# A change to a kernel

A Trainium2 kernel in Tile. Each change is traced through the code before it is run; then its result is given, and at the end why.

## The inputs

From the reference program:

~~~python
D_MODEL = 1024
BATCH = 1
SEQ = 512
DEPTH = 2
DEC_BATCH = 1
DEC_SEQ = 32
PAST_LEN = 512
CHUNK = 64
N_EVEN = (DEPTH + 1) // 2
N_ODD = DEPTH // 2
MIX_WIDTH = D_MODEL
SB_WIDTH = MIX_WIDTH // 2
SB_HEAD_DIM = 64
N_SB_HEADS = SB_WIDTH // SB_HEAD_DIM
SB_SCALE = SB_HEAD_DIM ** -0.5
Q_BLOCK = 128
D_RNN = MIX_WIDTH // 2
N_LRU_BLOCKS = 8
LRU_BLOCK = D_RNN // N_LRU_BLOCKS
CONV_W = 4
LRU_C = 8.0
IN_WIDTH = 3 * SB_WIDTH + 2 * D_RNN
POOL_WINDOWS = (2, 4, 8, 16)
N_POOL_GROUPS = len(POOL_WINDOWS)
POOL_GROUP = D_MODEL // N_POOL_GROUPS
POOL_BUF = max(POOL_WINDOWS) - 1
D_FF = -(-8 * D_MODEL // (3 * 256)) * 256
EPS = 1e-6
kernel_name = "stickbreak_rglru_pool_streaming_step"
_drawn_inputs = setup_inputs
def setup_inputs(seed: int = 0) -> dict:
    key = jax.random.key(seed)
    ks = jax.random.split(key, 32)
    def nrm(k, shape, scale=1.0):
        return jax.random.normal(k, shape, jnp.float32) * scale
    a0 = jax.random.uniform(ks[14], (N_EVEN, D_RNN), jnp.float32, minval=0.9, maxval=0.999) ** (1.0 / LRU_C)
    return {
        "x_prompt": nrm(ks[0], (BATCH, SEQ, D_MODEL)),
        "x_sample": nrm(ks[1], (DEC_BATCH, DEC_SEQ, D_MODEL)),
        "cache_sb_k": nrm(ks[2], (N_EVEN, DEC_BATCH, PAST_LEN, N_SB_HEADS, SB_HEAD_DIM)),
        "cache_sb_v": nrm(ks[3], (N_EVEN, DEC_BATCH, PAST_LEN, N_SB_HEADS, SB_HEAD_DIM)),
        "state_lru_h": nrm(ks[4], (N_EVEN, DEC_BATCH, D_RNN), 0.5),
        "state_lru_conv": nrm(ks[5], (N_EVEN, DEC_BATCH, CONV_W - 1, D_RNN)),
        "state_pool": nrm(ks[6], (N_ODD, DEC_BATCH, POOL_BUF, D_MODEL)),
        "hyb_w_in": nrm(ks[7], (N_EVEN, D_MODEL, IN_WIDTH), D_MODEL ** -0.5),
        "hyb_conv_w": nrm(ks[8], (N_EVEN, CONV_W, D_RNN), CONV_W ** -0.5),
        "hyb_conv_b": nrm(ks[9], (N_EVEN, D_RNN), 0.01),
        "hyb_rg_w": nrm(ks[10], (N_EVEN, N_LRU_BLOCKS, LRU_BLOCK, LRU_BLOCK), LRU_BLOCK ** -0.5),
        "hyb_rg_b": nrm(ks[11], (N_EVEN, D_RNN), 0.01),
        "hyb_ig_w": nrm(ks[12], (N_EVEN, N_LRU_BLOCKS, LRU_BLOCK, LRU_BLOCK), LRU_BLOCK ** -0.5),
        "hyb_ig_b": nrm(ks[13], (N_EVEN, D_RNN), 0.01),
        "hyb_lambda": jnp.log(a0) - jnp.log1p(-a0),
        "hyb_w_out": nrm(ks[15], (N_EVEN, MIX_WIDTH, D_MODEL), MIX_WIDTH ** -0.5),
        "pool_w": nrm(ks[16], (N_ODD, N_POOL_GROUPS, POOL_GROUP, POOL_GROUP), POOL_GROUP ** -0.5),
        "pool_scale": 1.0 + nrm(ks[17], (N_ODD, D_MODEL), 0.1),
        "norm_mix": 1.0 + nrm(ks[18], (DEPTH, D_MODEL), 0.1),
        "norm_ffn": 1.0 + nrm(ks[19], (DEPTH, D_MODEL), 0.1),
        "ffn_gate": nrm(ks[20], (DEPTH, D_MODEL, D_FF), D_MODEL ** -0.5),
        "ffn_up": nrm(ks[21], (DEPTH, D_MODEL, D_FF), D_MODEL ** -0.5),
        "ffn_down": nrm(ks[22], (DEPTH, D_FF, D_MODEL), D_FF ** -0.5),
        "norm_final": 1.0 + nrm(ks[23], (D_MODEL,), 0.1),
    }
def setup_inputs(seed=0):
    import zlib
    import numpy as np
    out = dict(_drawn_inputs(seed))
    spreads = {}
    factors = {'hyb_rg_b': 8.0, 'hyb_ig_b': 8.0}
    for name, (base, spread) in spreads.items():
        noise = np.random.default_rng([zlib.crc32(name.encode()), seed]).standard_normal(out[name].shape)
        drawn = base * np.exp(spread * noise) if base else spread * noise
        out[name] = __import__('jax').numpy.asarray(drawn.astype(out[name].dtype))
    for name, factor in factors.items():
        out[name] = (out[name] * factor).astype(out[name].dtype)
    return out
~~~

## The kernel

This version passes the check below. Parts that the changes do not touch are left out, as marked.

~~~python
import math
from contextlib import ExitStack
import concourse.bass as bass
import concourse.tile as tile
from concourse import mybir
from concourse.masks import make_identity
from concourse._compat import with_exitstack
F32 = mybir.dt.float32
F32R = mybir.dt.float32r
AF = mybir.ActivationFunctionType
ALU = mybir.AluOpType
P = 128
NS, NP = 32, 512
T = NS + NP
HN = T // 2
HALVES = ((0, slice(0, HN)), (1, slice(HN, T)))
LAST = (slice(0, NS + 256), slice(NS + 256, T))
# ... lines 18 to 26 left out
def kernel_body(
    ctx: ExitStack,
    tc: tile.TileContext,
    x_prompt, x_sample, cache_k, cache_v, st_h, st_conv, st_pool,
    w_in, conv_w, conv_b, rg_w, rg_b, ig_w, ig_b, lam, w_out,
    pool_w, pool_scale, norm_mix, norm_ffn, ffn_gate, ffn_up, ffn_down, norm_final,
    y_p, y_s, k_p, v_p, h_p, c_p, pl_p, k_s, v_s, h_s, c_s, pl_s,
):
    nc = tc.nc
    ve, ac, gp, pe = nc.vector, nc.scalar, nc.gpsimd, nc.tensor
# ... lines 37 to 44 stand in the diff
    lg, lp = opened("lp", "left")
    sl = ctx.enter_context(tc.tile_pool(name="sl", bufs=1, side="right"))
    hg, hp = opened("hp", "right")
    wg, wp = opened("wp", "right", 3)
    uid = [0]
    def nm(s):
        uid[0] += 1
        return f"{s}_{uid[0]}"
    def accp():
        return pacc.tile([P, 2, 512], F32, tag="acc", name=nm("acc"))
    def small(t="sm"):
        return psm.tile([P, 512], F32, tag=t, name=nm(t))
# ... lines 57 to 66 left out
    def phase(table):
        ins = ac.preload_act_table_set(table).ins
# ... lines 69 to 71 left out
    def act(*a, **k):
        i = ac.activation(*a, **k).ins
        for p in phases[0]:
            tc.add_manual_dep(i, p.name, nosync, reason="table")
        phases[1].append(i)
    W0 = w_in[0]
    xin = []
    for t in range(4):
        xt = scr(("sA", "sA", "sA", "sB", "sB")[t])
        nc.sync.dma_start(xt, x_prompt[0, P * t : P * (t + 1), :])
        xin.append(xt)
# ... lines 83 to 85 left out
    ac.dma_start(gvec, norm_mix[0].rearrange("(k p) -> k p", p=P))
# ... lines 87 to 110 left out
    for j in range(4):
        gp.affine_select(m01[32 * j : 32 * j + 32], m01[32 * j : 32 * j + 32], pattern=[[-1, NS]],
                         compare_op=ALU.is_gt, fill=0.0, base=0, channel_multiplier=1)
    mone = cst.tile([P, NS], F32, name="mone")
    gp.tensor_scalar(mone, m01, -1.0, 1.0, op0=ALU.mult, op1=ALU.add)
    cols0 = cst.tile([P, KD], F32, name="cols0")
    pc = small()
    pe.transpose(pc[:, :KD], gvec, ident[:KD, :KD])
    ve.tensor_copy(cols0, pc[:, :KD])
    cols = cst.tile([P, 96], F32, name="cols")
    col = lambda i: cols[:, i : i + 1] if i >= KD else cols0[:, i : i + 1]
    def load_w(src, nk):
        raw = wp.tile([P, 8, P], F32, tag="raw", name=nm("raw"))
        nc.sync.dma_start(raw[:, :nk], src.rearrange("(k p) m -> p k m", p=P))
        hi = wp.tile([P, 8, P], F32R, tag="whi", name=nm("whi"))
        ac.activation(hi[:, :nk], raw[:, :nk], AF.Copy)
        lo = wp.tile([P, 8, P], F32R, tag="wlo", name=nm("wlo"))
        ve.tensor_tensor(lo[:, :nk], raw[:, :nk], hi[:, :nk].bitcast(F32), op=ALU.subtract)
        return hi, lo
    def mm3(ps, w, wi, xh, xl, first, last, parts):
        wh, wl = w
        seq = [(wh, xh), (wh, xl), (wl, xh)]
        for j, (a, b) in enumerate(seq):
            for h, s in parts:
                pe.matmul(ps[:, h, : s.stop - s.start], lhsT=a[:, wi, :], rhs=b[:, s],
                          start=first and j == 0, stop=last and j == 2)
    def gemm_steps(ps, src, xh, xl, order=None, parts=HALVES):
        n = src.shape[0] // P
        step = 8 if n == 8 else n // 2
        w = [None]
        def one(pos, j, i):
            if j == 0:
                w[0] = load_w(src[pos * P : (pos + step) * P, :], step)
            mm3(ps, w[0], i, xh[pos + i], xl[pos + i], pos + j == 0, pos + j == n - 1, parts)
        return [lambda a=(pos, j, i): one(*a)
                for pos in range(0, n, step) for j, i in enumerate(order or range(step))]
# ... lines 147 to 149 left out
    x = big.tile([P, KD, T], F32, name="x")
    def finish_rs(ss, parts):
        rt = s2.tile([P, 8], F32, tag="rt", name=nm("rt"), bufs=1)
# ... lines 153 to 156 left out
    def spread(r, rt, ts):
        pb = small(), small()
        for t, s in enumerate(ts):
            n = s.stop - s.start
            o = pb[0][:, P * t : P * t + n] if t < 4 else pb[1][:, :n]
            pe.transpose(o, rt[:n, t : t + 1].to_broadcast([n, P]), ident[:n, :n])
        ac.activation(r[:, ts[0].start : ts[3].stop], pb[0], AF.Copy)
        ac.activation(r[:, ts[4]], pb[1][:, : ts[4].stop - ts[4].start], AF.Copy)
    class Norm:
        def __init__(self, gcol):
            self.gcol = gcol
            self.xh, self.xl = [], []
            self.acc = s2.tile([P, T + NS], F32, tag="nacc", name=nm("nacc"), bufs=1)[:, :T]
        def square(self, k):
            if k == 0:
                ac.activation(self.acc, x[:, k], AF.Square)
            else:
                t = s2.tile([P, T + NS], F32, tag="nsq", name=nm("nsq"), bufs=1)[:, :T]
                ac.activation(t, x[:, k], AF.Square)
                ve.tensor_add(self.acc, self.acc, t)
        def tiles(self, k):
            return [lp.tile([P, T], F32R, tag=f"x{p}{k}", name=nm("x" + p)) for p in "hl"]
        def split(self, k, f=None):
            g = col(self.gcol + k)
            h, l = self.tiles(k)
            (f or ac.activation)(h, x[:, k], AF.Copy, scale=g)
            ve.scalar_tensor_tensor(l, x[:, k], g, h.bitcast(F32), op0=ALU.mult, op1=ALU.subtract)
            self.xh.append(h)
            self.xl.append(l)
        def add(self, k):
            self.split(k)
            self.square(k)
        def rs_tok(self, parts):
            phase("sqrt_and_others")
            pr = small()
            sl = []
            for r0, c, a in parts:
                o = (slice(r0, r0 + a.shape[1]), c, c + 1)
                pe.matmul(pr[o[0], c : c + 1], lhsT=a, rhs=ones[:, 0:1], start=True, stop=True)
                sl.append(o)
            return finish_rs(pr, [(slice(0, P), 0, 4)] + sl[4:])
        def rs(self):
            r = self.r = s2.tile([P, T], F32, tag="rs", name=nm("rs"), bufs=1)
            ts = [slice(P * t, min(T, P * (t + 1))) for t in range(5)]
            rt = self.rs_tok([(0, t, self.acc[:, s]) for t, s in enumerate(ts)])
            spread(r, rt, ts)
    class Norm2(Norm):
        def tiles(self, k):
            b = fb(k, "xs")
            return rr(b[:, :T]), rr(b[:, T:])
    class Forms(Norm):
        names = ("b11", "n1", "n2", "b21", "t3", "t4", "b22")
        def __init__(self, gcol, t0):
            super().__init__(gcol)
            self.f, self.d, self.t0 = {}, {}, t0
        def tmp(self, i):
            b = hp.tile([P, T], F32, tag=f"h{'hl'[i % 2]}{self.t0 + i // 2}", name=nm("tmp"))
            return b[:, :HN], b[:, HN:]
        def form(self, n):
            if n not in self.f:
                i = 2 * self.names.index(n)
                if i == 12:
                    b = fb(12, n)
                    b = b[:, :1088], b[:, 1088:]
                else:
                    b = fb(i, n), fb(i + 1, n)
                self.f[n] = [rr(t).rearrange("p (k c) -> p k c", k=4) for t in b]
            return self.f[n]
        def put(self, n, j, src, scale=None):
            h, l = [t[:, j] for t in self.form(n)]
            if scale is None:
                ac.activation(h, src, AF.Copy)
                ve.tensor_tensor(l, src, h.bitcast(F32), op=ALU.subtract)
            else:
                ac.activation(h, src, AF.Copy, scale=scale)
                ve.scalar_tensor_tensor(l, src, scale, h.bitcast(F32), op0=ALU.mult, op1=ALU.subtract)
        def add(self, k):
            j, g = k % 4, col(self.gcol + k)
            x0, x1 = x[:, k, :HN], x[:, k, HN:]
            if k < 4:
# ... lines 237 to 239 left out
                self.put("b11", j, x0, g)
                ve.tensor_tensor(d, x0, x1, op=ALU.subtract)
                self.put("n1", j, d, g)
            else:
                d, g0 = self.d[j], col(self.gcol + j)
                (t, q), (r, _) = self.tmp(2 + 2 * (j % 3)), self.tmp(3 + 2 * (j % 3))
                ac.activation(t, x1, AF.Copy, scale=g)
                ve.scalar_tensor_tensor(q, d, g0, t, op0=ALU.mult, op1=ALU.add)
                self.put("n2", j, q, -1.0)
                self.put("b21", j, x0, g)
                ve.scalar_tensor_tensor(r, x[:, j, HN:], g0, t, op0=ALU.mult, op1=ALU.subtract)
                self.put("t3", j, r, -1.0)
                ve.scalar_tensor_tensor(q, x0, g, q, op0=ALU.mult, op1=ALU.subtract)
                self.put("t4", j, q, -1.0)
                self.put("b22", j, t)
            self.square(k)
    warm = accp()
# ... lines 257 to 259 left out
    for t in range(4):
        for h in range(2):
            px = small(("sm", "z")[h])
# ... lines 263 to 265 left out
    pxs = small()
# ... lines 267 to 269 left out
    for k in range(KD):
        n0.split(k, act)
    pc = small()
    pe.transpose(pc[:, :96], vec, ident[:96, :96])
    ve.tensor_copy(cols, pc[:, :96])
    junk = scr("sB")
    ss = cst.tile([P, 8], F32, name="ss")
    for t in range(4):
        ac.activation(junk, xin[t], AF.Square, accum_out=ss[:, t : t + 1])
# ... lines 279 to 299 left out
    ve.tensor_scalar(ly, lq_, 2.0, None, op0=ALU.add)
# ... lines 301 to 309 left out
    ve.scalar_tensor_tensor(sp, lq_, 2.0, ly2, op0=ALU.mult, op1=ALU.add)
# ... lines 311 to 313 left out
    ve.tensor_scalar(sp2, sp, 2.0, None, op0=ALU.mult)
# ... lines 315 to 318 left out
    for c in range(4):
# ... lines 320 to 327 left out
        Y = scr("sB")
# ... lines 329 to 377 left out
    def cached_k(p):
        pk = small()
# ... lines 380 to 383 left out
        ac.activation(kc, pk, AF.Copy)
        kcT.append(kc)
    mh = [hp.tile([P, T], F32R, tag=f"hh{p}", name=nm("mh")) for p in range(4)]
    ml = [hp.tile([P, T], F32R, tag=f"hl{p}", name=nm("ml")) for p in range(4)]
# ... lines 388 to 390 left out
    def stick(w, f):
        n = w.shape[1]
        r = f[:, ::-1]
        ve.tensor_tensor_scan(r, r, r, 1.0, op0=ALU.mult, op1=ALU.min)
        ve.tensor_mul(w[:, : n - 1], w[:, : n - 1], f[:, 1:n])
    def unit_z(p, i):
        N = P * (i + 1)
        wt, ft = scr("sA"), scr("sB")
        for r in range(2):
            s = slice(64 * r, 64 * r + 64)
            zp = small("z")
# ... lines 402 to 410 left out
            for t, fill in ((f, 1.0), (w, 0.0)):
                gp.affine_select(t[:, N - P :], t[:, N - P :], pattern=[[-1, P]], compare_op=ALU.is_gt, fill=fill,
# ... lines 413 to 415 left out
    def unit_t(p, i, r):
        N = P * (i + 1)
        pw = small()
# ... lines 419 to 421 left out
        ac.activation(wt[:, :N], pw[:, :N], AF.Copy)
        wts[p, i, r] = wt
    def unit_o(p, i):
        po = small()
# ... lines 426 to 430 left out
        ac.activation(mh[p][:, d], po[:, :P], AF.Copy)
        ve.tensor_tensor(ml[p][:, d], po[:, :P], mh[p][:, d].bitcast(F32), op=ALU.subtract)
    wts = {}
    def k_tok(p):
        pk = small()
# ... lines 436 to 438 left out
        ac.activation(ko, pk, AF.Copy)
        nc.sync.dma_start(k_p[0, 0].rearrange("(t p) h d -> p t (h d)", p=P)[:, :, P * p : P * (p + 1)],
                          ko.rearrange("p (t c) -> p t c", t=4))
    def k_smp(p):
        pk = small()
        pe.transpose(pk[:NS, :P], kT[p][:, 0:NS], ident)
        ks = big.tile([P, 512], F32, tag="ko", name=nm("ks"))
        ac.activation(ks[:NS, :P], pk[:NS, :P], AF.Copy)
        nc.sync.dma_start(k_s[0, 0].rearrange("t h d -> t (h d)")[:, P * p : P * (p + 1)], ks[:NS, :P])
    def v_tok(p):
        pk = small()
        for t in range(4):
            pe.transpose(pk[:, P * t : P * (t + 1)], vT[p][:, NS + P * t : NS + P * (t + 1)], ident)
        ac.activation(vtm[:, :, P * p : P * (p + 1)], pk.rearrange("p (t c) -> p t c", t=4), AF.Copy)
    def v_smp(p):
        pk = small()
        pe.transpose(pk[:NS, :P], vT[p][:, 0:NS], ident)
        ac.activation(vsm[:, P * p : P * (p + 1)], pk[:NS, :P], AF.Copy)
    vT = []
    parts = {}
    def split_in(name, p, t):
        i = 4 if name == "q" else 6
        h = hp.tile([P, 512], F32R, tag=f"hh{i}", name=nm(name + "h"))
        l = hp.tile([P, 512], F32R, tag=f"hh{i + 1}", name=nm(name + "l"))
        ac.activation(h, t[:, NS:T], AF.Copy)
        ve.tensor_tensor(l, t[:, NS:T], h.bitcast(F32), op=ALU.subtract)
        parts[name, p] = h, l
    def qkv(p):
        pq, pk, pv = accp, accp, accp
        def q_out(ps):
            q = hp.tile([P, T], F32, tag=f"hh{8 + p}", name=nm("q"))
            ve.scalar_tensor_tensor(half(q[:, :T]), ps[:, :, :HN], DH ** -0.5, rsv, op0=ALU.mult, op1=ALU.mult)
            qT.append(q)
            split_in("q", p, q)
        def k_out(ps):
            k = hp.tile([P, T], F32, tag=f"hl{8 + p}", name=nm("k"))
            ve.tensor_mul(half(k[:, :T]), ps[:, :, :HN], rsv)
            kT.append(k)
            split_in("k", p, k)
        def v_out(ps):
            v = s2.tile([P, T], F32, tag=("nacc", "nsq")[p % 2], name=nm("v"), bufs=1)
            ve.tensor_mul(half(v[:, :T]), ps[:, :, :HN], rsv)
            vT.append(v)
        return [f for j, out in enumerate((q_out, k_out, v_out))
                for f in steps(W0[:, 512 * j + P * p : 512 * j + P * (p + 1)], n0.xh, n0.xl, out)]
    def steps(src, xh, xl, out, **k):
        ps = []
        def first(f):
            ps.append(accp())
            fs.extend(gemm_steps(ps[0], src, xh, xl, **k))
        fs = []
        def go(j):
            if j == 0:
                first(None)
            fs[j]()
            if j == KD - 1:
                out(ps[0])
        return [lambda j=j: go(j) for j in range(KD)]
# ... lines 497 to 499 left out
    at = big.tile([P, P], F32, tag="at", name="at")
    def sample_z(r):
        s = slice(64 * r, 64 * r + 64)
        zp, zq = small("z"), small("z")
# ... lines 504 to 508 left out
        z, f = [scr(t)[:, :T] for t in ("sA", "sB")]
        for t, sg in ((f, -1.0), (z, 1.0)):
            act(t[:, 0:512], zp, AF.Sigmoid, scale=sg)
            act(t[:, 512:T], zq[:, :NS], AF.Sigmoid, scale=sg)
        ve.tensor_tensor(f[:, 512:T], f[:, 512:T], mone, op=ALU.max)
        ve.tensor_mul(z[:, 512:T], z[:, 512:T], m01)
        stick(z, f)
        wts["s", r] = z
    def sample_t(r, new):
        z = wts["s", r]
        pw = small()
        wt = s2.tile([P, 512], F32, tag="wt", name=nm("wt"))
        if new:
            pe.transpose(pw[:NS, :P], z[:, 512:T], ident)
            ac.activation(wt[:NS, :P], pw[:NS, :P], AF.Copy)
        else:
            for j in range(4):
                pe.transpose(pw[:, P * j : P * (j + 1)], z[:, P * j : P * (j + 1)], ident)
            ac.activation(wt, pw, AF.Copy)
        wts["s", r, new] = wt
    def sample_o(r):
        wt, wn = wts["s", r, 0], wts["s", r, 1]
        po = small()
# ... lines 532 to 536 left out
        for p in range(4):
            o = slice(32 * p, 32 * p + 32)
            ve.tensor_copy(at[o, 64 * r : 64 * r + 64], po[o, 64 * p : 64 * p + 64])
    def sample_out():
        pt = small()
        pe.transpose(pt[:, :P], at, ident)
        for p in range(4):
            ac.activation(mh[p][:, 0:NS], pt[:, NS * p : NS * (p + 1)], AF.Copy)
        for p in range(4):
            ve.tensor_tensor(ml[p][:, 0:NS], pt[:, NS * p : NS * (p + 1)], mh[p][:, 0:NS].bitcast(F32), op=ALU.subtract)
    def gate(c):
        def out(ps):
            g = hp.tile([P, T], F32, tag=f"hh{4 + c}", name=nm("G"))
            ve.tensor_mul(half(g), ps[:, :, :HN], rsv)
            t = s2.tile([P, T], F32, tag=("nacc", "nsq")[c % 2], name=nm("gt"), bufs=1)
            ac.activation(t, g, AF.Square, scale=0.044715 ** 0.5)
            ve.scalar_tensor_tensor(t, t, 1.0, g, op0=ALU.add, op1=ALU.mult)
            act(t, t, AF.Tanh, scale=(2.0 / math.pi) ** 0.5)
            ve.scalar_tensor_tensor(t, t, 1.0, g, op0=ALU.add, op1=ALU.mult)
            ve.scalar_tensor_tensor(t, t, 0.5, H[c], op0=ALU.mult, op1=ALU.mult)
            h = hp.tile([P, T], F32R, tag=f"hh{4 + c}", name=nm("mh"))
            l = hp.tile([P, T], F32R, tag=f"hl{4 + c}", name=nm("ml"))
            ac.activation(h, t, AF.Copy)
            ve.tensor_tensor(l, t, h.bitcast(F32), op=ALU.subtract)
            mh.append(h)
            ml.append(l)
        return steps(W0[:, 2048 + P * c : 2048 + P * (c + 1)], n0.xh, n0.xl, out)
    def add_x(ps, m):
        ve.tensor_add(half(x[:, m]), half(x[:, m]), ps[:, :, :HN])
    n1 = []
    def mix_out(m):
        def out(ps):
            add_x(ps, m)
            if m > 1:
                n1[0].add(m)
        return steps(w_out[0][:, P * m : P * (m + 1)], mh, ml, out, order=(4, 5, 6, 0, 1, 2, 7, 3))
    main = [f for p in range(4) for f in qkv(p)] + [f for c in range(4) for f in gate(c)]
# ... lines 574 to 581 left out
    free = 0
    for z, t, fs, a in sorted(us, key=lambda u: u[0]):
        t = max(z + 8, t, free)
        free = t + 3
        small_ones += [(z, fs[0], *a), (t, fs[1], *a, 0), (t + 1, fs[1], *a, 1), (free, fs[2], *a)]
    small_ones += [(free + 4, sample_out)]
    small_ones.sort(key=lambda e: e[0])
    with tc.manual_schedule(engines={mybir.EngineType.PE}):
        for n, f in enumerate(main):
            f()
            while small_ones and small_ones[0][0] <= n:
                _, g, *a = small_ones.pop(0)
                g(*a)
    assert not small_ones
    v_out()
    lg.__exit__(None, None, None)
# ... lines 598 to 621 stand in the diff
        def due(self, fp):
            k = (fp - 1) // 2
            fs = [f for f in (4 * k - 2, 4 * k - 1, 4 * k + 1, 4 * k) if f >= 0]
            return fs if fp else [], (0, 1) if fp == PAIRS else (1 - fp % 2,)
        def rows(self, fp):
            fs, hs = self.due(fp)
            for h in hs:
# ... lines 629 to 655 stand in the diff
                    for u, src in enumerate((ffn_gate, ffn_up)):
                        w = src[self.l][512 * kh : 512 * (kh + 1), P * f : P * (f + 1)].rearrange("(k p) m -> p k m", p=P)
                        if b:
# ... lines 659 to 673 stand in the diff
            self.blocks(n("t1"), (f1, 0), (f1, 1))
            self.blocks(n("a11"), (f0, 0))
# ... lines 676 to 737 stand in the diff
                sup.done((a, fp))
# ... lines 739 to 783 stand in the diff
                    (wh, wl), (a, b) = sup.row(f, m // 4), hid[f]
                    for j, (lt, r) in enumerate(((wh, a), (wh, b), (wl, a))):
                        pe.matmul(ps, lhsT=lt[:, c], rhs=r[:, s], start=i == 0 and j == 0,
# ... lines 787 to 800 stand in the diff
                for n, f in enumerate(prods):
# ... lines 802 to 814 stand in the diff
    TS = [(NS, P)] + [(NS + P - 15 + BW * t, P) for t in range(3)] + [(T - NL - 15, NL + 15), (0, NS)]
    bm = hp.tile([P, 4 * BW], F32, name="bm").rearrange("p (g c) -> p g c", g=4)
    bf = hp.tile([P, 512], F32, name="bf").rearrange("p (g c) -> p g c", g=4)
    bl = big.tile([P, 512], F32, tag="ko", name="bl")[:, : 4 * (NL + NS)].rearrange("p (g c) -> p g c", g=4)
    def band(o, win, off):
        n = o.shape[1]
        gp.affine_select(o, o, pattern=[[1, n]], compare_op=ALU.is_ge, fill=0.0, base=off, channel_multiplier=-1)
        gp.affine_select(o, o, pattern=[[-1, n]], compare_op=ALU.is_ge, fill=0.0, base=win - 1 - off, channel_multiplier=1)
# ... lines 823 to 850 left out
    def pool_load():
        wb = fb(8, "pw"), fb(9, "pw")
# ... lines 853 to 857 left out
    hist = big.tile([P, P], F32, tag="at", name="hist")[:, :120].rearrange("p (k t) -> p k t", k=KD)
    ptb = []
    def pool_hist(i):
        pw, hraw = pool["w"], pool["hraw"]
        if not i:
            ph = small()
            pe.transpose(ph[:, :120], hraw[:120, :P], ident[:120, :120])
            ve.tensor_copy(hist, ph[:, :120].rearrange("p (t k) -> p k t", k=KD))
            ptb.append(slot("pts"))
        phh = small()
# ... lines 868 to 870 left out
        ac.activation(ptb[0][32:47, 512 * i : 512 * (i + 1)], phh[32:47], AF.Copy)
    pwl = []
    n2 = []
    def after0(m, *_):
        if m == 0:
            n2.append(Norm2(8))
            pool["h"] = rr(fb(12, "pwh")[:, :2048])
            pool["lb"] = fb(10, "pwl"), fb(11, "pwl")
        n2[0].add(m)
        if m in (1, 2):
            pool_hist(m - 1)
        if m >= 4:
            g = m - 4
            pw = pool["w"]
            h = pool["h"][:, 512 * g : 512 * (g + 1)]
            ac.activation(h, pw[g], AF.Copy)
            pwl.append(rr(pool["lb"][g // 2][:, 512 * (g % 2) : 512 * (g % 2 + 1)]))
            ve.tensor_tensor(pwl[g], pw[g], h.bitcast(F32), op=ALU.subtract)
# ... lines 889 to 895 stand in the diff
    pts = [ptb[0][:, 512 * i : 512 * (i + 1)] for i in range(2)]
    na30 = cst.tile([P, 30], F32, name="na30")
    pst = cst.tile([P, KD, 30], F32, name="pst")
    for o, c0 in ((0, NS - 15), (15, T - 15)):
        ve.tensor_copy(na30[:, o : o + 15], n2.acc[:, c0 : c0 + 15])
        gp.tensor_mul(pst[:, :, o : o + 15], x[:, :, c0 : c0 + 15],
                      cols[:, 8:16].unsqueeze(2).to_broadcast([P, KD, 15]))
# ... lines 903 to 909 stand in the diff
            o = pi[:n, 256 * (k // 2 % 2) : 256 * (k // 2 % 2 + 1)]
            hi, lo = pwh[:, 256 * k : 256 * (k + 1)], pwl[k // 2][:, 256 * (k % 2) : 256 * (k % 2 + 1)]
            for j, (l, r) in enumerate(((n2.xh[k], hi), (n2.xl[k], hi), (n2.xh[k], lo))):
                pe.matmul(o, lhsT=l[:, c : c + n], rhs=r, start=k % 2 == 0 and j == 0, stop=k % 2 == 1 and j == 2)
    def pool_mid(pi, t, i, eng):
        n = TS[t][1]
        o = (pts[i] if t == 5 else ptm[t][:, 512 * i : 512 * (i + 1)])[:n]
        if eng:
            ve.tensor_scalar(o, pi[:n], rt[:n, t : t + 1], None, op0=ALU.mult)
        else:
            ac.activation(o, pi[:n], AF.Copy, scale=rt[:n, t : t + 1])
    def pool_state(hf):
        pq = small()
        for k in range(4):
            pe.transpose(pq[:30, P * k : P * (k + 1)], pst[:, 4 * hf + k, :], ident)
        so = s2.tile([P, 512], F32, tag="wt", name=nm("so"))
        ac.activation(so[:30], pq[:30], AF.Copy, scale=rt[:30, 6:7])
        gp.dma_start(pl_s[0, 0][:, 512 * hf : 512 * (hf + 1)], so[0:15])
        gp.dma_start(pl_p[0, 0][:, 512 * hf : 512 * (hf + 1)], so[15:30])
    n3 = Forms(16 + 8, 0)
    def pool_out(m):
# ... lines 931 to 933 left out
        pa, pb = small("z"), small()
        for o, l, r in (
            (pa[:, NS : NS + P], ptm[0][:, c], bf[:, g]),
            (pa[:, NS + P : HN], ptm[1][:, c], bm[:, g]),
            (pb[:, :BW], ptm[2][:, c], bm[:, g]),
            (pb[:, BW : 2 * BW], ptm[3][:, c], bm[:, g]),
            (pa[:, :NS], pts[i][:47, ci], bl[:47, g, NL:]),
            (pb[:, 2 * BW : HN], ptm[4][: NL + 15, c], bl[: NL + 15, g, :NL]),
        ):
            pe.matmul(o, lhsT=l, rhs=r, start=True, stop=True)
        for h, pp in enumerate((pa, pb)):
            xs = x[:, m, h * HN : (h + 1) * HN]
            ve.scalar_tensor_tensor(xs, pp[:, :HN], col(40 + m), xs, op0=ALU.mult, op1=ALU.add)
        n3.add(m)
    with tc.manual_schedule(engines={mybir.EngineType.PE}):
        ps = [(small(), 0), (small("z"), 0), (small("z"), 0)]
        for t in range(3):
            pool_in(ps[t][0], t, 0)
            if t == 2:
                rt = n2.rs_tok([(0, j, a2[:, c : c + n]) for j, (c, n) in enumerate(TS)] + [(0, 6, na30)])
        for t in range(3):
            pool_mid(ps[t][0], t, 0, t % 2)
# ... lines 956 to 971 stand in the diff
        prods = strassen(supply, n3, 0, first)
        for m in range(4, KD):
# ... lines 974 to 980 stand in the diff
        prods.pop(0)()
        prods.pop(0)()
        scales(n3)
        for f in prods:
            f()
    TT = [(slice(0, NS), y_s[0])] + [(slice(NS + P * t, NS + P * (t + 1)), y_p[0][P * t : P * (t + 1)]) for t in range(4)]
    def final(sup, hid):
        fs, _ = sup.due(PAIRS)
        grow = fb(0, "grow")[:, :D]
        gp.dma_start(grow, norm_final.rearrange("(o d) -> o d", o=1).to_broadcast([P, D]))
        fss = cst.tile([P, 16], F32, name="fss")
        fin = {}
        def begin(t):
            s, _ = TT[t]
            n = s.stop - s.start
# ... lines 996 to 1003 stand in the diff
        def add(t, fs, stop):
            s, _ = TT[t]
            n = s.stop - s.start
            for h in range(2):
                for i, f in enumerate(fs):
                    (wh, wl), (a, b) = sup.row(f, h), hid[f]
                    for j, (lt, r) in enumerate(((a, wh), (b, wh), (a, wl))):
                        pe.matmul(fin[t][h][:n], lhsT=lt[:, s], rhs=r, start=False,
                                  stop=stop and i == len(fs) - 1 and j == 2, skip_group_check=True)
        def out(t):
            s, dst = TT[t]
            n = s.stop - s.start
            y = slot("y")
            q = fss[:n, 3 * t : 3 * t + 3]
            for h in range(2):
                ac.activation(y[:n, 512 * h : 512 * (h + 1)], fin[t][h][:n], AF.Square, accum_out=q[:, h : h + 1])
# ... lines 1020 to 1022 left out
            for h in range(2):
                c = slice(512 * h, 512 * (h + 1))
                ve.scalar_tensor_tensor(y[:n, c], fin[t][h][:n], q[:, 2:3], grow[:n, c], op0=ALU.mult, op1=ALU.mult)
                (ac if h else nc.sync).dma_start(dst[:, c], y[:n, c])
            give(y)
        phase("sqrt_and_others")
        for t in range(3):
            begin(t)
            add(t, fs[:-1], False)
        for t in range(3):
            add(t, fs[-1:], True)
            out(t)
        for t in range(3, 5):
# ... lines 1036 to 1042 stand in the diff
    "hyb_w_in", "hyb_conv_w", "hyb_conv_b", "hyb_rg_w", "hyb_rg_b", "hyb_ig_w", "hyb_ig_b", "hyb_lambda", "hyb_w_out",
    "pool_w", "pool_scale", "norm_mix", "norm_ffn", "ffn_gate", "ffn_up", "ffn_down", "norm_final",
]
_OUTS = [
    ((1, 512, 1024), "float32"), ((1, 32, 1024), "float32"),
    ((1, 1, 512, 8, 64), "float32"), ((1, 1, 512, 8, 64), "float32"),
    ((1, 1, 512), "float32"), ((1, 1, 3, 512), "float32"), ((1, 1, 15, 1024), "float32"),
    ((1, 1, 32, 8, 64), "float32"), ((1, 1, 32, 8, 64), "float32"),
    ((1, 1, 512), "float32"), ((1, 1, 3, 512), "float32"), ((1, 1, 15, 1024), "float32"),
]
def kernel(**inputs):
# ... lines 1054 to 1060 left out
    for name in _INS:
        a = _np.ascontiguousarray(inputs[name])
        arrays[f"in_{name}_dram"] = a
        args.append(nc.dram_tensor(f"in_{name}_dram", a.shape, _mybir.dt.from_np(a.dtype), kind="ExternalInput").ap())
    for i, (shape, dtype) in enumerate(_OUTS):
        dt = _mybir.dt.from_np(_np.dtype(dtype))
        args.append(nc.dram_tensor(f"out_{i}_dram", shape, dt, kind="ExternalOutput").ap())
# ... lines 1068 to 1071 left out
~~~

## The check

Each version is built for the chip and then run in the instruction-level simulator with its race detector on. The run must end, and the outputs must be finite and agree with the reference within bounds. A version can fail by a data race, a semaphore race, a deadlock, NaN or inf, wrong values, a read of memory that it has not written, or a refusal by the build. The simulator fills memory that was never written with NaN and refuses most reads of bytes that still belong to an earlier tile. Tile gives a tile its slot at its first write; tiles of one tag take their slots in the order in which the code first writes them, while other ready work may be reordered; a deadlock over slots is found when the kernel is built. The race detector takes semaphore waits and drains, with what follows from them, as order. Queue order serves between TensorE's matmuls and transposes, except in the row-tile case below; on another engine it does not order a compute instruction's write after an earlier compute instruction's read, whatever the distance. It also counts as data races, when nothing orders them, two engines on one PSUM bank and 32-partition quadrant, reads included; two matmuls from different row tiles of one tiling mode into one bank and quadrant; and two Pool instructions in which different Q7 cores both read or both write the same 16 partitions, the cores being counted from each operand's start partition. A wait on an engine's compute instruction covers its earlier compute instructions. Most reads of SBUF or PSUM bytes last written under another tensor's name are refused, padding included.

## Change 1, to the kernel above

~~~diff
--- before.py
+++ after.py
@@ -37,8 +37,9 @@
     cst = ctx.enter_context(tc.tile_pool(name="cst", bufs=1))
     big = ctx.enter_context(tc.tile_pool(name="big", bufs=1))
     s2 = ctx.enter_context(tc.tile_pool(name="s2", bufs=2))
-    pacc = ctx.enter_context(tc.tile_pool(name="pacc", bufs=2, space=bass.MemoryType.PSUM))
     psm = ctx.enter_context(tc.tile_pool(name="psm", bufs=2, space=bass.MemoryType.PSUM))
+    pguard = tc.tile_pool(name="pacc", bufs=2, space=bass.MemoryType.PSUM, reuse_waits="tile")
+    pacc = pguard.__enter__()
     def opened(name, side, bufs=1):
         guard = tc.tile_pool(name=name, bufs=bufs, side=side, reuse_waits="tile")
         return guard, guard.__enter__()
@@ -598,24 +599,38 @@
     lp2 = ctx.enter_context(tc.tile_pool(name="lp2", bufs=1, side="left", reuse_waits="tile"))
     def fb(i, n):
         return lp2.tile([P, 2176 if i == 12 else 1088], F32, tag=f"fb{i}", name=nm(n))
-    spare, held = [(0, i) for i in range(6)], {}
-    clock = [0]
+    spare, held = list(range(6)), {}
     def slot(n, dt=F32):
-        spare.sort()
-        when, i = spare.pop(0)
+        i = spare.pop(0)
         t = (sl if i < 6 else sl2).tile([P, 1024], dt, tag=f"w{i}", name=nm(n))
         held[id(t)] = t, i
-        clock.append(when)
         return t
-    def give(*ts, when=None):
+    def give(*ts):
         for t in ts:
-            spare.append((clock[0] if when is None else when, held.pop(id(t))[1]))
+            spare.append(held.pop(id(t))[1])
     v = lambda ap: ap.rearrange("p (u k m) -> p u k m", u=2, k=4)
     PAIRS = DFF // P // 2
+    class Steps:
+        def __init__(self):
+            self.now, self.todo = 0, []
+        def later(self, n, f):
+            self.todo.append((self.now + n, f))
+        def tick(self, sup=None):
+            self.now += 1
+            due = [t for t in self.todo if t[0] <= self.now]
+            self.todo = [t for t in self.todo if t[0] > self.now]
+            for _, f in due:
+                f()
+            if sup:
+                sup.ahead()
+        def flush(self):
+            while self.todo:
+                self.tick()
+    beat = Steps()
     class Supply:
         def __init__(self, l):
-            self.l, self.raw, self.w, self.at = l, {}, {}, {}
-            self.steps = []
+            self.l, self.raw, self.w, self.due_at = l, {}, {}, {}
+            self.loads, self.work = [], []
             for fp in range(PAIRS):
                 self.pair(fp)
             self.rows(PAIRS)
@@ -629,27 +644,24 @@
                 for f in fs[::2]:
                     r = ffn_down[self.l][P * (f // 2 * 2) : P * (f // 2 * 2 + 2), 512 * h : 512 * (h + 1)]
                     r = r.rearrange("(i p) c -> p i c", p=P)
-                    self.load((f // 2, h), lambda t, r=r: bool(nc.sync.dma_start(t.rearrange("p (i c) -> p i c", i=2), r)))
+                    self.load((f // 2, h), lambda t, r=r: nc.sync.dma_start(t.rearrange("p (i c) -> p i c", i=2), r))
                     self.split((f // 2, h), (f // 2, h))
         def row(self, f, h):
             return [t.rearrange("p (i c) -> p i c", i=2)[:, f % 2] for t in self.need((f // 2, h))]
-        def free(self, ns, when):
-            give(*[self.raw.pop(n) for n in ns], when=when)
-        def load(self, n, f):
+        def load(self, n, f, wait=5):
             def go():
-                t = self.raw[n] = slot(f"r{n[0]}")
-                self.at[n] = clock.pop() + 20 * f(t)
-            self.steps.append((1, go))
+                self.raw[n] = slot(f"r{n[0]}")
+                f(self.raw[n])
+                self.due_at[n] = beat.now + wait
+            self.loads.append((n, go))
         def split(self, n, *drop):
             def go():
-                raw = self.raw[n]
-                hi = slot(f"h{n[0]}", F32R)
+                hi, lo, raw = slot(f"h{n[0]}", F32R), slot(f"l{n[0]}", F32R), self.raw[n]
                 ac.activation(hi, raw, AF.Copy)
-                lo = slot(f"l{n[0]}", F32R)
                 ve.tensor_tensor(lo, raw, hi.bitcast(F32), op=ALU.subtract)
                 self.w[n] = hi, lo
-                self.free(drop, max(self.at[n], clock.pop(), clock.pop()) + 16)
-            self.steps.append((2, go))
+                give(*[self.raw.pop(d) for d in drop])
+            self.work.append((2, (n,), go))
         def blocks(self, n, *which):
             def go(t):
                 for b, (f, kh) in enumerate(which):
@@ -659,15 +671,14 @@
                             gp.dma_start(v(t)[:, u], w, accum_op=ALU.add)
                         else:
                             nc.sync.dma_start(v(t)[:, u], w)
-                return len(which)
-            self.load(n, go)
+            self.load(n, go, 3 + 4 * len(which))
         def add(self, n, a, b, *drop):
             def go():
                 t = self.raw[n] = slot(f"r{n[0]}")
                 ve.tensor_add(t, self.raw[a], self.raw[b])
-                self.at[n] = max(self.at[a], self.at[b], clock.pop()) + 8
-                self.free(drop, self.at[n])
-            self.steps.append((1, go))
+                self.due_at[n] = beat.now + 1
+                give(*[self.raw.pop(d) for d in drop])
+            self.work.append((1, (a, b), go))
         def pair(self, fp):
             n = lambda s: (s, fp)
             f0, f1 = 2 * fp, 2 * fp + 1
@@ -676,62 +687,71 @@
             self.split(n("a11"))
             self.split(n("t1"))
             self.add(n("t2"), n("t1"), n("a11"), n("t1"), n("a11"))
+            self.blocks(n("t3"), (f1, 0), (f0, 0))
+            self.split(n("t2"))
             self.rows(fp)
-            self.split(n("t2"))
-            self.blocks(n("t3"), (f1, 0), (f0, 0))
             self.blocks(n("a12"), (f0, 1))
+            self.split(n("t3"), n("t3"))
             self.split(n("a12"))
             self.add(n("t4"), n("t2"), n("a12"), n("t2"), n("a12"))
-            self.split(n("t3"), n("t3"))
             self.blocks(n("a22"), (f1, 1))
             self.split(n("a22"), n("a22"))
             self.split(n("t4"), n("t4"))
-        def step(self):
-            self.steps.pop(0)[1]()
-        def fill(self):
-            while self.steps and len(spare) >= self.steps[0][0]:
-                self.step()
+        def run(self):
+            self.work.pop(0)[2]()
+        def begin(self):
+            self.loads.pop(0)[1]()
+        def ready(self):
+            return self.work and len(spare) >= self.work[0][0] and all(r in self.raw for r in self.work[0][1])
+        def ahead(self):
+            if self.ready() and all(self.due_at[r] <= beat.now for r in self.work[0][1]):
+                self.run()
+            while self.loads and len(spare) > 2 and len(self.raw) < 6:
+                self.begin()
         def need(self, n):
             while n not in self.w:
-                self.step()
+                if self.ready():
+                    self.run()
+                else:
+                    self.begin()
             return self.w[n]
         def done(self, n):
             give(*self.w.pop(n))
-            self.fill()
     supply = Supply(0)
-    supply.fill()
+    supply.need(("t1", 0))
     n1.append(Forms(16, 8))
     n1[0].add(0)
     n1[0].add(1)
     for m in range(2, KD):
         for f in mix_out(m):
             f()
-    for guard in (wg, hg):
+    for guard in (wg, hg, pguard):
         guard.__exit__(None, None, None)
     hp = ctx.enter_context(tc.tile_pool(name="hp2", bufs=1, side="right", reuse_waits="tile"))
     sc = ctx.enter_context(tc.tile_pool(name="sc2", bufs=2, side="right", reuse_waits="tile"))
     sl2 = ctx.enter_context(tc.tile_pool(name="sl2", bufs=1, side="right", reuse_waits="tile"))
-    spare += [(0, i) for i in range(6, 17)]
-    ORDER = (("a11", "b11"), ("t1", "n1"), ("t2", "n2"), ("a12", "b21"), ("t3", "t3"), ("a22", "t4"), ("t4", "b22"))
+    spare += range(6, 17)
+    pone = ctx.enter_context(tc.tile_pool(name="pone", bufs=4, space=bass.MemoryType.PSUM, reuse_waits="tile"))
+    def one(n):
+        return pone.tile([P, 512], F32, tag="one", name=nm(n))
+    ORDER = (("a11", "b11"), ("t1", "n1"), ("t2", "n2"), ("t3", "t3"), ("a12", "b21"), ("a22", "t4"), ("t4", "b22"))
     def strassen(sup, nin, fp, hid):
         st = {}
         def product(i, u):
             if i == 0 and u == 0:
                 st["s"], st["u"] = [sc.tile([P, 2 * T], F32, tag=t, bufs=1, name=nm(t)).rearrange("p (f c) -> p f c", f=2) for t in "su"]
             if i == 0:
-                st["xy", u] = accp()
                 st["abc", u] = [sc.tile([P, HN], F32, tag=t, name=nm(t)) for t in "abc"]
-            if i == 1:
-                st["z", u] = small("z")
+            bank = "XZXXYXZ"[i]
+            first = i in (0, 1, 4)
+            if first:
+                st[bank, u] = (small("z") if bank == "Z" else one("xy"))[:, :HN]
+            o = st[bank, u]
             a, b = ORDER[i]
             (wh, wl), (bh, bl) = [v(w) for w in sup.need((a, fp))], nin.form(b)
-            X, Y = st["xy", u][:, 0, :HN], st["xy", u][:, 1, :HN]
-            Z = st["z", u][:, :HN] if i else None
-            o = (X, Z, X, Y, X, X, Z)[i]
-            first = i in (0, 1, 3)
+            beat.tick(sup)
             mms = [m for k in range(4) for m in ((wh[:, u, k], bh[:, k]), (wh[:, u, k], bl[:, k]))]
             mms += [(wl[:, u, k], bh[:, k]) for k in range(4)]
-            clock[0] += len(mms)
             for n, (lt, r) in enumerate(mms):
                 pe.matmul(o, lhsT=lt, rhs=r, start=first and n == 0, stop=n == 11, skip_group_check=True)
             if u:
@@ -739,45 +759,50 @@
             pa, pb, pc = st["abc", u]
             s, out = st["s"], st["u" if u else "s"]
             h0, h1 = slice(0, HN), slice(HN, T)
+            def gate(j):
+                ve.tensor_mul(s[:, j, h1], s[:, j, h1], nin.r[:, h1])
+                beat.later(1, lambda: act(s[:, j], s[:, j], AF.Silu))
+                beat.later(2 if j else 1, lambda: ve.tensor_mul(s[:, j], s[:, j], nin.r))
             if i == 0:
-                ac.activation(pa, X, AF.Copy)
+                ac.activation(pa, o, AF.Copy)
             elif i == 2:
-                ac.activation(pb, X, AF.Copy)
+                ac.activation(pb, o, AF.Copy)
             elif i == 3:
-                ve.tensor_tensor(out[:, 0, h0], Y, pa, op=ALU.add)
+                ac.activation(pc, o, AF.Copy)
+                Z = st["Z", u]
+                beat.later(1, lambda: ve.scalar_tensor_tensor(out[:, 1, h1], Z, -1.0, pc, op0=ALU.mult, op1=ALU.subtract))
             elif i == 4:
-                ac.activation(pc, X, AF.Copy)
-                ve.scalar_tensor_tensor(out[:, 1, h1], Z, -1.0, pc, op0=ALU.mult, op1=ALU.subtract)
+                ve.tensor_tensor(out[:, 0, h0], o, pa, op=ALU.add)
+                if not u:
+                    beat.later(1, lambda: ve.tensor_mul(s[:, 0, h0], s[:, 0, h0], nin.r[:, h0]))
             elif i == 5 and u == 0:
-                ve.scalar_tensor_tensor(s[:, 1, h0], X, -1.0, nin.r[:, h0], op0=ALU.mult, op1=ALU.mult)
-                ve.tensor_mul(s[:, 1, h1], s[:, 1, h1], nin.r[:, h1])
-                act(s[:, 1], s[:, 1], AF.Silu)
-                ve.tensor_mul(s[:, 1], s[:, 1], nin.r)
+                ve.scalar_tensor_tensor(s[:, 1, h0], o, -1.0, nin.r[:, h0], op0=ALU.mult, op1=ALU.mult)
+                gate(1)
             elif i == 5:
-                ve.scalar_tensor_tensor(out[:, 1, h0], X, -1.0, s[:, 1, h0], op0=ALU.mult, op1=ALU.mult)
-                ve.tensor_mul(out[:, 1, h1], out[:, 1, h1], s[:, 1, h1])
-                hidden(out[:, 1], 1)
+                def up():
+                    ve.scalar_tensor_tensor(out[:, 1, h0], o, -1.0, s[:, 1, h0], op0=ALU.mult, op1=ALU.mult)
+                    ve.tensor_mul(out[:, 1, h1], out[:, 1, h1], s[:, 1, h1])
+                beat.later(1, up)
+                hidden(2, out[:, 1], 1)
+            elif i == 6 and u == 0:
+                ve.tensor_tensor(s[:, 0, h1], o, pb, op=ALU.add)
+                gate(0)
             elif i == 6:
-                ve.tensor_tensor(out[:, 0, h1], Z, pb, op=ALU.add)
-                if u == 0:
-                    ve.tensor_mul(s[:, 0], s[:, 0], nin.r)
-                    act(s[:, 0], s[:, 0], AF.Silu)
-                    ve.tensor_mul(s[:, 0], s[:, 0], nin.r)
-                else:
-                    ve.tensor_mul(out[:, 0], out[:, 0], s[:, 0])
-                    hidden(out[:, 0], 0)
-        def hidden(t, i):
+                ve.tensor_tensor(out[:, 0, h1], o, pb, op=ALU.add)
+                beat.later(1, lambda: ve.tensor_mul(out[:, 0], out[:, 0], s[:, 0]))
+                hidden(1, out[:, 0], 0)
+        def hidden(n, t, i):
             f = 2 * fp + i
-            a, b = [hp.tile([P, T], F32R, tag=f"h{p}{f % 6}", name=nm("h" + p)) for p in "hl"]
-            ac.activation(a, t, AF.Copy)
-            ve.tensor_tensor(b, t, a.bitcast(F32), op=ALU.subtract)
-            hid[f] = a, b
+            a, b = hid[f] = [hp.tile([P, T], F32R, tag=f"h{p}{f % 6}", name=nm("h" + p)) for p in "hl"]
+            beat.later(n, lambda: ac.activation(a, t, AF.Copy))
+            beat.later(n + 1, lambda: ve.tensor_tensor(b, t, a.bitcast(F32), op=ALU.subtract))
         return [lambda i=i, u=u: product(i, u) for i in range(7) for u in range(2)]
     def ffn(sup, nin, after=None, first=None, last=None, mid=()):
         hid = first or {}
         def down(fp):
             fs, hs = sup.due(fp)
-            def one(m, hf, s):
+            def bank(m, hf, s):
+                beat.tick(sup)
                 c = slice(P * (m % 4), P * (m % 4 + 1))
                 ps = small()[:, :HN]
                 for i, f in enumerate(fs):
@@ -787,14 +812,13 @@
                                   stop=i == len(fs) - 1 and j == 2)
                 xs = x[:, m, s]
                 ve.tensor_add(xs, xs, ps)
-                clock[0] += 3 * len(fs)
                 if hf:
                     if fp == PAIRS:
                         after(m)
                     if m % 4 == 3:
                         for f in fs[::2]:
                             sup.done((f // 2, m // 4))
-            return [lambda a=(m, hf, s): one(*a) for h in hs for m in range(4 * h, 4 * h + 4) for hf, s in HALVES] if fs else []
+            return [lambda a=(m, hf, s): bank(*a) for h in hs for m in range(4 * h, 4 * h + 4) for hf, s in HALVES] if fs else []
         for fp in range(PAIRS):
             if fp or not first:
                 prods, sums = strassen(sup, nin, fp, hid), down(fp)
@@ -802,13 +826,15 @@
                     if n == 4 and fp < len(mid):
                         mid[fp]()
                     f()
-                    if n > 2 and sums:
-                        sums.pop(0)()
+                    for _ in range(0 if n < 5 else 3 if n == 5 else 1):
+                        if sums:
+                            sums.pop(0)()
         if last:
             last()
         if after:
             for f in down(PAIRS):
                 f()
+        beat.flush()
         return hid
     BW = HN - NS - P
     NL = 512 - P - 3 * BW
@@ -889,7 +915,9 @@
     def scales(n):
         n.rs()
         phase("silu_and_others")
-    with tc.manual_schedule(engines={mybir.EngineType.PE}):
+    ET = mybir.EngineType
+    queues = {ET.PE, ET.DVE, ET.Activation, ET.SP}
+    with tc.manual_schedule(engines=queues):
         ffn(supply, n1[0], after0, last=pool_load, mid=(lambda: scales(n1[0]), bands))
     n2 = n2[0]
     pwh = pool["h"]
@@ -903,7 +931,7 @@
     a2 = n2.acc
     ptm = [slot("ptm") for t in range(5)]
     supply = Supply(1)
-    supply.fill()
+    supply.need(("t1", 0))
     def pool_in(pi, t, i):
         c, n = TS[t]
         for k in range(4 * i, 4 * i + 4):
@@ -956,16 +984,16 @@
         todo = [(3, 0), (4, 0), (5, 0), (0, 1), (1, 1), (2, 1), (3, 1), (4, 1), (5, 1)]
         for j, (t, i) in enumerate(todo):
             if j % 2 == 0:
-                pa = accp()
-            pool_in(pa[:, j % 2], t, i)
+                pa = one("pa"), one("pb")
+            pool_in(pa[j % 2], t, i)
             if j % 2:
                 for b, (t, i) in enumerate(todo[j - 1 : j + 1]):
-                    pool_mid(pa[:, b], t, i, b)
+                    pool_mid(pa[b], t, i, b)
             if j == 5:
                 pool_out(0)
             if j == 7:
                 pool_out(1)
-        pool_mid(pa[:, 0], 5, 1, 0)
+        pool_mid(pa[0], 5, 1, 0)
         pool_out(2)
         pool_out(3)
         first = {}
@@ -974,7 +1002,6 @@
             pool_out(m)
             if m == 7:
                 give(*ptm, *ptb)
-                supply.fill()
             if m in (4, 6):
                 pool_state(m == 6)
             prods.pop(0)()
@@ -996,8 +1023,7 @@
             if t in (0, 3):
                 fin[t] = small(), small()
             else:
-                a = accp()
-                fin[t] = a[:, 0], a[:, 1]
+                fin[t] = one("fa"), one("fb")
             for m in range(KD):
                 pe.matmul(fin[t][m // 4][:n, P * (m % 4) : P * (m % 4 + 1)], lhsT=x[:, m, s], rhs=ident, is_transpose=True,
                           start=m % 4 == 0, stop=False, skip_group_check=True)
@@ -1036,7 +1062,7 @@
             begin(t)
             add(t, fs, True)
             out(t)
-    with tc.manual_schedule(engines={mybir.EngineType.PE}):
+    with tc.manual_schedule(engines=queues):
         final(supply, ffn(supply, n3, first=first))
 _INS = [
     "x_prompt", "x_sample", "cache_sb_k", "cache_sb_v", "state_lru_h", "state_lru_conv", "state_pool",
~~~

### Trace

1. The hunks, in order.
- Pools: `psm` opens first, and `pacc` becomes a guard that can be closed.
- `slot`/`give`: `spare` becomes a FIFO of ints, the clock goes, and `Steps`/`beat` adds deferred lambdas.
- `Supply`: `steps` splits into `loads` and `work`. `split` takes `hi` and `lo` together.
- `pair`: the t3 load and split move earlier. New are `run`, `begin`, `ready` and `ahead`; `need` gets a new body. `fill()` becomes `need(("t1", 0))`.
- `pguard` closes with `wg` and `hg`. `pone` opens with 4 PSUM slots, tag "one".
- `ORDER` swaps products 3 and 4. Banks follow "XZXXYXZ". Epilogues and `hidden` are deferred.
- `down`: `one` is renamed `bank` and ticks. Sums start at n = 5. `beat.flush()` ends `ffn`.
- `manual_schedule` covers PE, DVE, ACT and SP.
- The pool stage and `final` take `one()` tiles. Two `fill()` calls go.

2. PSUM space. `psm` has tags "sm" and "z" at 2 bufs, so 4 banks. `pacc` has 2 × 2 banks, closed before `pone` takes 4. The peak is 8 of the 8 banks that the Trainium skill, page "PSUM — Partial Sum Buffer", gives. The printed `accp` users (`steps`, `warm`) run before the close, and both later users are replaced by `one()`. Each X, Y and Z tile owns a bank, so `start=first and n == 0` clears no other group's bits.

3. Arithmetic. X sums a11, t2, t3, a22 at i = 0, 2, 3, 5. `pa`, `pb` and `pc` are copied after i = 0, 2, 3, that is after a11, t2 and t3, as before. Y is a12 at i = 4 with `first`. Z is t1 at i = 1 and t4 at i = 6, and its deferred read fires at the next tick, ahead of the i = 6 matmuls. `s[:, 0]` gets `r` on h0 after i = 4 and on h1 in `gate(0)`, then Silu, then `r`. That equals the old product.

4. Order of deferred work, ignoring sums. Let the tick at product n be n. Product (5,0) at n = 10 queues Silu for 11 and the multiply for 12. Product (5,1) at n = 11 queues `up` for 12, behind the multiply in `todo`, so the order holds. Product (6,0) at n = 12 queues Silu and multiply for 13, in that order. Product (6,1) queues its multiply and copy for 14 and the subtract for 15. Sums add ticks between products, which fires entries earlier but never swaps them. At fp + 1 the new `s` and `u` tiles are first written at n = 7, after ticks 14 and 15. No swap is found.

5. Readers of `hid`. `due(1)` gives f = 1, 0, and its sums start at n = 5 of fp = 1, after the writes. For fp = 11, k = 5 and `fs` is [18, 19, 21, 20]. In layer 0, `down(PAIRS)` ticks first: tick 14 writes `a` of f = 20. The bank then reads `hid[20]` as `(wh, b)` in the same call, while `b` of f = 20 is queued for tick 15. Product (6,1) at n = 13 queued it, and one sum may follow it.

6. The sums decide this. `due(10)` has k = 4, `hs = (1,)`, so there are 8 sums: three at n = 5, then one each at n = 6 to 10. None follows n = 13, so there is no extra tick. With product 13 at tick τ, `hidden(1, out[:, 0], 0)` queues the copy at τ+1 and the subtract into `b` at τ+2. The first `bank` of `down(PAIRS)` ticks to τ+1, then traces `pe.matmul(ps, lhsT=lt[:, c], rhs=r[:, s], ...)` with `r = b` of `hid[20]`. `last()` is `pool_load`, whose printed lines hold no tick. `sup.row` calls `need`, which does not tick. So `b` of f = 20 is read before any instruction writes it.

7. Check of `fs` for PAIRS. `D_FF` = 2816, so there are 22 tiles and PAIRS = 11. k = (11−1)//2 = 5, and the list (4k−2, 4k−1, 4k+1, 4k) is (18, 19, 21, 20). f = 20 is `2 * fp + i` at fp = 10, i = 0, the tile from step 6. For f = 21, product 11 at τ−2 queues the copy at τ and the subtract at τ+1, in time for this bank. Only the low part of f = 20 is late.

8. What that read meets. The tile has tag "hl2" (20 % 6) in `hp2` with bufs 1, and its earlier tenant is `b` of f = 14. Tile gives the slot at the first write, which is traced one tick after this read, so no write-to-read edge exists. The matmul reads either bytes never written under this name or a tile with no slot yet. How the builder treats a read traced before a first write is not in the printed lines, and the Trainium skill does not say.

9. Could line 801's loop add a tick? It is `for n, f in enumerate(prods)` with the printed body, and `if last:` follows directly. The printed `ffn` has no flush between them. `beat.flush()` stands after `down(PAIRS)`. In layer 1 `after` is None, so the flush precedes `final`, and that layer is safe on this point.

10. The layer 1 first pair. Products 0 to 3 run between `pool_out` calls, two more follow, then `scales(n3)`. The first use of `nin.r` is after i = 4, later than `scales`. The leftover entries at τ+1 and τ+2 fire in fp = 1, before its sums at n = 5. This closes.

11. Slots before the FFN. With six slots, `need(("t1", 0))` loads t1 and a11 (spare 4), splits a11 (spare 2), then splits t1 (spare 0). It fits exactly. For layer 1, 17 slots minus `pts` and five `ptm` leaves 11, provided the layer 0 slots were all returned by `done`. `ahead` keeps at least two spare and caps `raw` at 6. If `need` met an empty `spare` with work not ready, `begin` would raise at build. Work and load orders follow the same sequence, and no such case is found by hand.

12. "one" slots. Each pair allocates X0, X1, Y0, Y1 into four slots. X1 is last read by `up` at tick 12, before the next pair writes. In the pool stage two X tiles are live after the `pa` pairs end. `final` holds t = 1 and t = 2 in four slots, and t = 4 begins after `out(1)`. With queues in code order, every release is traced before the reuse.

13. Weighing. Banks, arithmetic and slot counts close. The fault of steps 6 to 8 follows from the printed tick counts on every schedule: the first bank of layer 0's last `down` reads the low part of `hid[20]` one tick before its write. The forecast is a refused read of unwritten or earlier-tenant memory. A build refusal of the unwritten tile is second, and a scheduling deadlock third.

Verdict before the run: it reads memory that it has not written, or goes out of bounds (chance of passing: 7 in 100).

### Result

The version read memory that it had not written, or went out of bounds.

~~~text
RuntimeError: Attempt to read data for sbuf tensor hl_1057_7395 (id: 772) accessed memory that's potentially conflicting with
  - hl_902_6248 (line 796, id: 659)
~~~

## Trying a fix

Step 6 found this. `hl_1057_7395` is the low part `b`, fitting `hid[20]`; `hl_902_6248`, from line 796 in `hidden`, fits its earlier tenant on tag "hl2". A repair must trace the queued subtract before `down(PAIRS)`; moving `beat.flush()` ahead serves both layers.

~~~diff
--- before.py
+++ after.py
@@ -830,4 +830,5 @@
                         if sums:
                             sums.pop(0)()
+        beat.flush()
         if last:
             last()
@@ -835,5 +836,4 @@
             for f in down(PAIRS):
                 f()
-        beat.flush()
         return hid
     BW = HN - NS - P
~~~

The flush traces the multiply, copy and subtract left by product (6, 1) before any closing bank reads `hid[20]`. `down(PAIRS)` defers nothing itself, and layer 1 still flushes before `final`. No tile or bank is added. Earlier sums begin at n = 5, after the previous pair's leftovers. The remaining risk is a second fault hidden behind this one, in layer 1 or in the four manual queues; passing is likelier than not. Chance of passing: 77 in 100.

The patched version passed the check.

The run confirms that moving the flush cures the fault in the simulator; the patched version was not run on a chip. The multiply, copy and subtract left by product (6, 1) are now traced before `pool_load` and the first closing bank. That bank's tick no longer traces the first two, nor the subtract for `hid[21]`, which was due at the same tick; that is a small part of the deferral. The text of the try says that a repair must trace the queued subtract before `down(PAIRS)`. That is stricter than needed: it must be traced before the first matmul that reads `b`, so the first bank's own tick would do. The two flush ticks call no `ahead`. `hidden` still enters `hid[f]` before its writes. Setting it in the deferred subtract would not cure the order by itself: the early bank would find no `hid[20]` and the build would stop with a `KeyError`, which only shows the fault sooner.

## Why change 1 failed

Tile orders a read after the writes traced before it. A handle in `hid` is no write, so a matmul traced ahead of the subtract gets no wait on it. In the starting kernel, `hidden` wrote both parts before `hid[f] = a, b`.

By the code, a chip is harmed too: nothing orders the matmul after the subtract, so it can add a stale low part into `x[:, 0]`. The error is likely small (not run).

The trace in hindsight. Step 6 decided it, and the counts in steps 6 and 7 hold. It rested on the left-out lines of `pool_load` holding no tick, which the result supports. The patched version flushes before `pool_load`, so it does not depend on them.

Step 2 says "both later users are replaced by `one()`". The diff replaces three: the `xy` tile of `strassen`, the `pa` pairs of the pool stage and the tiles of `final`.

Step 4 says that `s` and `u` "are first written at n = 7". That holds for `s`, but the write to `u` is queued at n = 7 and fires at tick 8.

Step 11 says "`ahead` keeps at least two spare". Only its loads do; its `run` can start a split at two spare, which leaves 0 when the split drops nothing. It also says that "Work and load orders follow the same sequence", but `pair` loads t1 before a11 and t3 before the rows, while its work splits a11 before t1 and the rows before t3.

The doubt in step 8 is settled: the check ended in a refused read, not in a refusal of the early read by the build. The trace named no second fault, and the passing run showed none.

To carry over. When a change defers writes through a tick queue while publishing the tile handle at once, count the ticks from where each write is queued to its first reader, and see that the write is traced before that reader. Look above all after the last loop trip, where too few ticks may follow before the reader.
